# A change to a kernel

A Trainium2 kernel in raw Bass. Each change is traced through the code before it is run; then its result is given, and at the end why.

## The inputs

From the reference program:

~~~python
D_MODEL = 1024
BATCH = 1
SEQ = 256
DEPTH = 2
HEAD_DIM = 64
D_MIX = D_MODEL
SSM_WIDTH = D_MIX // 4
SSM_CH = 16
SSM_GROUPS = SSM_WIDTH // SSM_CH
SSM_STATE = 64
ATTN_HEADS = (D_MIX - SSM_WIDTH) // (2 * HEAD_DIM)
MLA_HEADS = ATTN_HEADS
MLA_NOPE = HEAD_DIM
MLA_ROPE = HEAD_DIM // 2
MLA_V = HEAD_DIM
MLA_Q_RANK = 192
MLA_KV_RANK = 128
NSA_HEADS = ATTN_HEADS
NSA_KV_HEADS = 2
NSA_REP = NSA_HEADS // NSA_KV_HEADS
NSA_DIM = HEAD_DIM
CMP_BLOCK = 32
CMP_STRIDE = 16
SEL_BLOCK = 64
SEL_TOPN = 8
WINDOW = 256
REL_BUCKETS = 32
REL_MAX_DIST = 128
XATTN_HEADS = 4
XATTN_DIM = D_MODEL // XATTN_HEADS
MEM_TOKENS = 256
FF_DENSE = 2816
N_EXPERTS = 8
TOP_K = 2
FF_EXPERT = 3584
Q_BLOCK = 128
ROPE_THETA = 10000.0
EPS = 1e-6
NEG_INF = -1e30
FORCE = 1e9
N_DENSE = (DEPTH + 1) // 2
N_MOE = DEPTH // 2
MLA_WIDTH = MLA_HEADS * MLA_V
NSA_WIDTH = NSA_HEADS * NSA_DIM
IN_COLS = sum(IN_SPLITS)
kernel_name = "hymba_s5_mla_nsa_moe_trunk"
~~~

The reference program's inputs, by name, type and shape:

~~~text
x: float32 [1, 256, 1024]
mem: float32 [1, 256, 1024]
w_in: float32 [2, 1024, 1778]
w_out: float32 [2, 1024, 1024]
mix_norm: float32 [2, 1024]
out_norm: float32 [2, 1024]
ssm_a_re: float32 [2, 16, 64]
ssm_a_im: float32 [2, 16, 64]
ssm_b_re: float32 [2, 16, 64, 16]
ssm_b_im: float32 [2, 16, 64, 16]
ssm_c_re: float32 [2, 16, 16, 64]
ssm_c_im: float32 [2, 16, 16, 64]
ssm_d: float32 [2, 256]
ssm_log_dt: float32 [2, 16]
ssm_w_glu: float32 [2, 256, 256]
mla_q_norm: float32 [2, 192]
mla_w_uq: float32 [2, 192, 576]
mla_kv_norm: float32 [2, 128]
mla_w_ukv: float32 [2, 128, 768]
nsa_cmp_pe: float32 [2, 2, 32, 64]
nsa_cmp_w1: float32 [2, 2, 2048, 64]
nsa_cmp_w2: float32 [2, 2, 64, 64]
rel_bias: float32 [32, 6]
xattn_norm: float32 [2, 1024]
mem_norm: float32 [2, 1024]
xattn_wq: float32 [2, 1024, 1024]
xattn_wkv: float32 [2, 1024, 2048]
xattn_wo: float32 [2, 1024, 1024]
ffn_norm: float32 [2, 1024]
dense_w_gate: float32 [1, 1024, 2816]
dense_w_up: float32 [1, 1024, 2816]
dense_w_down: float32 [1, 2816, 1024]
moe_router: float32 [1, 1024, 8]
moe_w_gate: float32 [1, 8, 1024, 3584]
moe_w_up: float32 [1, 8, 1024, 3584]
moe_w_down: float32 [1, 8, 3584, 1024]
final_norm: float32 [1024]
~~~

## The kernel

This version passes the check below. Parts that the changes do not touch are left out, as marked.

~~~python
import math
from contextlib import ExitStack
import concourse.bass as bass
from concourse import mybir
import numpy as np
ALU = mybir.AluOpType
ACT = mybir.ActivationFunctionType
AX = mybir.AxisListType
F32 = mybir.dt.float32
F32R = mybir.dt.float32r
U32 = mybir.dt.uint32
I32 = mybir.dt.int32
P = 128
D = 1024
KD = D // P
T = 256
TT = T // P
# ... lines 18 to 25 left out
XH = 4
# ... lines 27 to 33 left out
RING = 6
SLOT = 2048
COMMON = 27
DENSE_CHUNKS = 3 * DENSE_PIECES
MOE_CHUNKS = 3 * MOE_PIECES
LAYER_CHUNKS = COMMON + DENSE_CHUNKS
assert LAYER_CHUNKS % RING == 0 and MOE_CHUNKS % RING == 0
CHUNKS = LAYER_CHUNKS + COMMON + NE * MOE_CHUNKS
MOE_FIRST = LAYER_CHUNKS + COMMON
# ... lines 43 to 49 left out
C_MIX, C_OUT, C_XN, C_MEM, C_FFN = 0, 8, 16, 24, 32
# ... lines 51 to 60 left out
JOBS = []
def _job(name, eng, chunk=None):
    JOBS.append((name, eng, chunk))
for _i in range(4):
    _job(f"hT{_i}", "dve")
for _i, (_n, _e) in enumerate((("u", "act"), ("zA", "act"), ("zB", "act"), ("q0", "dve"), ("q1", "dve"))):
# ... lines 67 to 81 left out
for _i in range(LEAD):
    _job(f"s{_i}", "dve")
for _i in range(HEADS):
    if _i + LEAD < HEADS:
        _job(f"s{_i + LEAD}", "dve")
    if _i in MEMK:
        _job(f"mk{MEMK[_i]}", "act", 7 + MEMK[_i])
    if _i in STATES:
# ... lines 90 to 97 left out
for _i in range(4):
    _job(f"yT{_i}", "dve")
for _i in range(2):
    _job(f"wo{_i}_0", "dve")
# ... lines 102 to 112 stand in the diff
        _job(f"xp{_i + 1}", "dve")
    _job(f"xo{_i}", "dve")
# ... lines 115 to 122 stand in the diff
PLAIN = [j[0] for j in JOBS if j[2] is None]
INDEX_STEPS = 18
# ... lines 125 to 136 left out
def trunk(nc, x, mem, weights, lparams, consts, onehot, relb, fgain, out, scratch, routed, expert_out, mem_cols):
    with ExitStack() as ctx:
# ... lines 139 to 144 left out
        def sem(name):
            return ctx.enter_context(nc.semaphore(name))
        ring = sb("ring", [P, RING, SLOT])
        attn = sb("attn", [P, 3 * SLOT])
        h = sb("h", [P, TT, D])
        row = sb("row", [P, TT, D])
        col = sb("col", [P, KD, T])
# ... lines 152 to 171 left out
        small = sb("small", [P, 512])
# ... lines 173 to 183 left out
        upper = over("upper", [P, 3, SLOT], "attn")
        lower = over("lower", [P, RING, SLOT], "ring")
        colu = over("colu", [P, KD, T], "xv")
        coll = over("coll", [P, KD, T], "xk")
        xeu = [over("xeu0", [P, KD, P], "xk"), over("xeu1", [P, KD, P], "col")]
        xel = [over("xel0", [P, KD, P], "g"), over("xel1", [P, KD, P], "col", KD * P)]
        htu = over("htu", [P, 2, 512], "big", 1024)
        htl = over("htl", [P, 2, 512], "pt")
        colr = over("colr", [P, KD, T], "col")
        memr = over("memr", [P, KD, T], "memraw")
        xor = over("xor", [P, KD, T], "big", KD * T)
# ... lines 195 to 204 left out
        ident = cs("ident")
# ... lines 206 to 208 left out
        half = cs("half")
        cols = lpv("cols")
# ... lines 211 to 231 left out
        w1f = lpv("w1")
# ... lines 233 to 239 left out
        xq = big[:, 0, :, :]
        xo = big[:, 1, :, :]
        ss = small[:, 0:8]
        rstd = small[:, 8:16]
# ... lines 244 to 254 left out
        ssh = small[:, 436:440]
        banks = [ctx.enter_context(nc.psum_tensor(f"bank{i}", [P, 512], F32)) for i in range(8)]
        ob = [banks[5], banks[6]]
        yb = banks[7]
        landed = [sem(f"landed{i}") for i in range(RING)]
        weights_used = sem("weights_used")
# ... lines 261 to 274 left out
        act_drained = lsem("act_drained")
        dve_drained = lsem("dve_drained")
# ... lines 277 to 280 left out
        ss_ready = lsem("ss_ready")
        rstd_ready = lsem("rstd_ready")
        z_ready = lsem("z_ready")
        scan_ready = lsem("scan_ready")
        ar1 = sem("ar1")
# ... lines 286 to 288 left out
        row_ready = lsem("row_ready")
# ... lines 290 to 307 left out
        gu_done = sem("gu_done")
# ... lines 309 to 316 stand in the diff
        hT_done = sem("hT_done")
        ffn_added = sem("ffn_added")
# ... lines 319 to 322 left out
        moe = [ExpertPass(moe_sems, i) for i in range(2)]
# ... lines 324 to 332 left out
        def bank(name):
            return banks[index(name) % ROT]
        def wait_free(eng, l, name):
# ... lines 336 to 338 left out
            old, by, _ = JOBS[n]
            eng.wait_ge(act_drained[l] if by == "act" else dve_drained[l], DRAINS[by].index(old) + 1)
        def wait_tile(eng, l, name):
            c = JOBS[index(name)][2]
            if c is None:
                eng.wait_ge(mm_done[l], PLAIN.index(name) + 1)
            else:
                eng.wait_ge(weights_used, l * LAYER_CHUNKS + RING + c + 1)
        def wait_drained(eng, l, name):
            by = JOBS[index(name)][1]
            eng.wait_ge(act_drained[l] if by == "act" else dve_drained[l], DRAINS[by].index(name) + 1)
        def kv_group(i):
            return (i % NH) // 3
        def f32(ap):
            return ap.bitcast(F32)
        def split_product(pe, to, x_up, x_lo, w_up, w_lo, start, stop):
            pe.matmul(to, x_up, w_up, start=start, stop=False, skip_group_check=True)
            pe.matmul(to, x_up, w_lo, start=False, stop=False, skip_group_check=True)
            return pe.matmul(to, x_lo, w_up, start=False, stop=stop, skip_group_check=True)
# ... lines 358 to 363 left out
        def layer_chunk_upper(act, l, c):
            act.wait_ge(landed[c % RING], 16 * (LAYER_CHUNKS // RING * l + c // RING + 1))
            if c >= 2:
# ... lines 367 to 403 stand in the diff
                        ins.then_inc(gu_done, 1)
                ins.then_inc(weights_used, 1)
            def turn(i, n):
                pe.wait_ge(hid_done, TT * n + TT)
# ... lines 408 to 426 stand in the diff
                part(i + 1, 0, n + 1)
# ... lines 428 to 435 stand in the diff
            with pe.Fori(1, (DENSE_PIECES - 1) // 2) as r:
# ... lines 437 to 441 left out
            pe.wait_ge(weights_used, RING + LAYER_CHUNKS)
        lg = bigf[:, 3072:3088].rearrange("p (t e) -> p t e", t=TT)
# ... lines 444 to 449 left out
        wd = bigf[:, 3168:3176]
        router = cs("router")
# ... lines 452 to 461 stand in the diff
            pe.matmul(banks[6][:, 0:8], before, sel[:, 0, :], start=True, stop=True)
            pe.matmul(banks[6][:, 8:16], before, sel[:, 1, :], start=True, stop=False)
            pe.matmul(banks[6][:, 8:16], ones, sel[:, 0, :], start=False, stop=True)
            pe.matmul(banks[6][:, 16:24], ones, sel[:, 0, :], start=True, stop=False)
            pe.matmul(banks[6][:, 16:24], ones, sel[:, 1, :], start=False, stop=True).then_inc(route_pe, 1)
            pe.wait_ge(route, 2)
# ... lines 468 to 481 left out
        N = MOE_PIECES
# ... lines 483 to 489 stand in the diff
                    w = slice(k * 512, (k + 1) * 512)
                    kk = 4 * half + k
                    ins = split_product(pe, banks[i % 2][:, :], xeu[buf][:, kk, :], xel[buf][:, kk, :], up[:, w], lo[:, w],
                                        half == 0 and k == 0, half == 1 and k == 3)
                ins.then_inc(used, 1)
# ... lines 495 to 499 left out
            def down(i, g, start=False, stop=False, final=False):
                up, lo = operands(3 * i + 2 if final else 3 * i + 4, 3 * g + (3 if final else 5))
                pe.wait_ge(m["ht"], m.at("ht", g + 1))
                for f in range(2):
                    x = slice(f * P, (f + 1) * P)
                    for nn in range(2):
                        w = slice(f * 1024 + nn * 512, f * 1024 + (nn + 1) * 512)
                        ins = split_product(pe, banks[3 + nn][:, :], htu[:, i % 2, x], htl[:, i % 2, x], up[:, w], lo[:, w],
# ... lines 508 to 513 stand in the diff
                        ins = pe.matmul(banks[5 + k // 4][:, (k % 4) * P:(k % 4 + 1) * P], row[:, t, k * P:(k + 1) * P], oh[:, t, :],
# ... lines 515 to 560 left out
            gather_first()
# ... lines 562 to 568 stand in the diff
                    ins = split_product(pe, banks[0][:, :], xeu[0][:, kk, :], xel[0][:, kk, :], up[:, w], lo[:, w],
                                        half == 0 and k == 0, half == 1 and k == 3)
                ins.then_inc(used, 1)
# ... lines 572 to 574 left out
            expert(NE - 2, 0, NE // 2)
# ... lines 576 to 587 stand in the diff
                    else:
# ... lines 589 to 600 stand in the diff
                silu(i + 1, n + 1)
# ... lines 602 to 609 stand in the diff
            up(4)
            step(0, 0)
            step(1, 1)
            with act.Fori(1, (DENSE_PIECES - 1) // 2 - 1) as r:
                step(0, 2 * r, r)
                step(1, 2 * r + 1, r)
            step(DENSE_PIECES - 3, DENSE_PIECES - 3)
            step(DENSE_PIECES - 2, DENSE_PIECES - 2, chunks=1)
            copy_units(DENSE_PIECES - 1, DENSE_PIECES - 1)
        def moe_act(act, m, used, base, land, first, features):
# ... lines 620 to 626 stand in the diff
            def copy_units(i, g):
                act.wait_ge(m["htr"], m.at("htr", g + 1))
                act.activation(htu[:, i % 2, 0:256], banks[2][:, 0:256], ACT.Copy).then_inc(m["ht_up"], 1)
            def copy_onehot():
                act.wait_ge(m["oh_t"], m.at("oh_t", 1))
                act.activation(ohT, banks[7][:, 0:256], ACT.Copy).then_inc(m["oh"], 1)
            def gathered(e, buf):
                act.wait_ge(m["gathered"], m.at("gathered", e + 1))
                for k in range(KD):
                    act.activation(xeu[buf][:, k, :], banks[5 + k // 4][:, (k % 4) * P:(k % 4 + 1) * P], ACT.Copy,
                                   scale=cols[:, C_FFN + k:C_FFN + k + 1]).then_inc(m["xe_up"], 1)
            def expert_rows(e, chunks):
                act.wait_ge(used, base + chunks)
# ... lines 640 to 651 left out
            def expert(e, buf, more=True):
# ... lines 653 to 662 left out
                else:
                    copy_onehot()
                    step(0, e, N - 2, c=3 * (N - 2) + 5, chunks=1)
# ... lines 666 to 671 stand in the diff
            up(2, 0)
# ... lines 673 to 676 left out
            with act.Fori(0, NE // 2 - 1) as pair:
                expert(2 * pair, 0)
# ... lines 679 to 685 stand in the diff
                for t in range(TT):
# ... lines 687 to 696 stand in the diff
                product(i + 1, n + 1)
# ... lines 698 to 710 stand in the diff
            low(4)
# ... lines 712 to 719 left out
            for c in range(2):
                layer_chunk_lower(dve, 1, c)
            dve.wait_ge(weights_used, RING + LAYER_CHUNKS)
# ... lines 723 to 729 stand in the diff
                n[0] += 1
# ... lines 731 to 737 stand in the diff
                    link(dve.max_index(idx[:, :], eight[:, 0:8], lg[:, t, :]))
                    if choice is oh1:
# ... lines 740 to 751 left out
            link(dve.tensor_copy(cnt, banks[6][:, 16:24]))
# ... lines 753 to 758 stand in the diff
            link(dve.tensor_scalar(wd[:, 2:4], wd[:, 0:2], 1.0, None, ALU.add))
            link(dve.reciprocal(wd[:, 2:4], wd[:, 2:4]))
# ... lines 761 to 764 left out
        def moe_dve(dve, m, tile, first, routing):
# ... lines 766 to 770 left out
            def gathered(e, buf):
                for k in range(KD):
                    if k % 4 == 0:
                        dve.wait_ge(m["xe_up"], m.at("xe_up", KD * e + k + 4))
# ... lines 775 to 777 left out
            def low(c, e, n=0):
                lower_part(dve, first, c, m["upper"], m.at("upper", MOE_CHUNKS * e + c + 1 + n), m["split"])
# ... lines 780 to 821 left out
            def add_last():
                dve.wait_ge(m["merged"], m.at("merged", 4))
                for t in range(TT):
                    for nn in range(2):
                        q = 2 * t + nn
                        dve.wait_ge(m["scat"], m.at("scat", q + 1))
                        hs = h[:, t, nn * 512:(nn + 1) * 512]
# ... lines 829 to 837 stand in the diff
            low(3, 0)
            low(4, 0)
# ... lines 840 to 846 left out
        def moe_pool(pool, m, tile):
            places = cs("iota")[:, tile * P:(tile + 1) * P]
            n = [0]
            def link(ins):
                n[0] += 1
                ins.then_inc(m["index"], 1)
                pool.wait_ge(m["index"], m.at("index", n[0]))
# ... lines 854 to 859 stand in the diff
            pool.tensor_tensor(choice[:, :, 1, :], sel, oh1, ALU.subtract)
            link(pool.tensor_scalar(base8, iota8, float(P), -float(P) * tile, ALU.mult, ALU.add))
# ... lines 862 to 942 left out
        def _(pe):
# ... lines 944 to 956 left out
            def transpose_rows(stage, src=row, tiles=range(4)):
                for i in tiles:
                    for t in range(TT):
                        turn_blocks(stage, src, (i,), t)
# ... lines 961 to 963 left out
            def features_out(name, c, x_up, x_lo, stage=None):
                up, lo = split_chunk(c)
                wait_free(pe, l, name)
                for m in range(2):
                    for k in range(KD):
                        if stage and m == 0 and k % 2 == 0:
                            wait_drained(pe, l, f"{stage}T{k // 2}")
                        w = slice(k * 256 + m * P, k * 256 + (m + 1) * P)
                        ins = split_product(pe, bank(name)[:, m * T:(m + 1) * T], up[:, w], lo[:, w],
                                            x_up[:, k, :], x_lo[:, k, :], k == 0, k == KD - 1)
                finish(name, ins)
# ... lines 975 to 1024 left out
            for l in range(L):
# ... lines 1026 to 1193 left out
                pe.wait_ge(row_ready[l], 4)
                transpose_rows("y")
                wait_drained(pe, l, "yT3")
                tokens_out("wo0", 15, colr, xor)
# ... lines 1198 to 1204 stand in the diff
                        for m in range(2):
# ... lines 1206 to 1216 stand in the diff
                    for kt in range(2):
                        for t in range(TT):
# ... lines 1219 to 1222 left out
                for i in range(XH):
# ... lines 1224 to 1227 left out
                    for m in range(2):
                        for kt in range(2):
                            a = i * 256 + m * P
# ... lines 1231 to 1249 stand in the diff
            with pe.If(v == 1):
                moe_pe(pe, moe[1], weights_used, CHUNKS)
# ... lines 1252 to 1254 left out
        def _(act):
            A = act.activation
            seq = [0]
            def link(ins):
                seq[0] += 1
                ins.then_inc(act_seq, 1)
                act.wait_ge(act_seq, seq[0])
            def drained(ins):
                ins.then_inc(act_drained[l], 1)
# ... lines 1264 to 1277 stand in the diff
                    for k in range(2):
                        kk = 2 * i + k
                        ins = A(to[:, kk, :], bank(f"{stage}T{i}")[:, k * T:(k + 1) * T], ACT.Copy,
                                scale=cols[:, gain + kk:gain + kk + 1])
                    ins.then_inc(tr_upper[l], 1)
            act.wait_ge(p_pool, 1)
            for t in range(TT):
                A(row[:, t, :], row[:, t, :], ACT.Copy, scale=rstd[:, 6 + t:7 + t]).then_inc(p_act, 1)
            for i in range(4):
# ... lines 1287 to 1289 left out
                A(memraw[:, 2 * i:2 * i + 2, :], banks[i][:, :], ACT.Copy).then_inc(p_act, 1)
            for l in range(L):
# ... lines 1292 to 1388 left out
                def memory_values(m):
                    for t in range(TT):
                        wait_tile(act, l, f"mv{m}_{t}")
                        drained(A(xv[:, t, m * 512:(m + 1) * 512], bank(f"mv{m}_{t}")[:, :], ACT.Copy))
# ... lines 1393 to 1397 left out
                drained(A(pt[:, 0, :], bank("gl")[:, :], ACT.Tanh, scale=0.5))
                layer_chunk_upper(act, l, MEM_VALUES + 3)
                act.wait_ge(rstd_ready[l], 3)
                for t in range(TT):
                    for s, (a, n) in enumerate(((0, 256), (256, 384), (640, 384))):
                        ins = A(row[:, t, a:a + n], row[:, t, a:a + n], ACT.Copy, scale=rstd[:, 2 * s + t:2 * s + t + 1])
                    ins.then_inc(row_ready[l], 1)
# ... lines 1405 to 1407 left out
                for c in range(16, 21):
# ... lines 1409 to 1415 stand in the diff
                    for t in range(TT):
# ... lines 1417 to 1449 stand in the diff
                moe_act(act, moe[1], weights_used, RING + CHUNKS, landed, CHUNKS, lambda: None)
            with act.Else():
                act.nop()
            act.wait_ge(f_pool, 1)
            for t in range(TT):
                A(row[:, t, :], h[:, t, :], ACT.Copy, scale=rstd[:, t:t + 1]).then_inc(f_act, 1)
        @block.vector
        def _(dve):
            seq = [0]
            def link(ins):
                seq[0] += 1
                ins.then_inc(dve_seq, 1)
                dve.wait_ge(dve_seq, seq[0])
            def drained(ins):
                ins.then_inc(dve_drained[l], 1)
            def settled(name):
                dve.wait_ge(dve_drained[l], DRAINS["dve"].index(name) + 1)
            def tt(out, a, b, op):
                return dve.tensor_tensor(out, a, b, op)
            def squares(src, junk, to):
                return dve.tensor_tensor_reduce(junk, src, src, 1.0, 0.0, ALU.mult, ALU.add, to)
            def mean_eps(a, n, width):
                return dve.tensor_scalar(ss[:, a:a + n], ss[:, a:a + n], 1.0 / width, EPS, ALU.mult, ALU.add)
            def transposes_lower(stage, to, gain, n, tiles=range(4), up=colr):
                for i in tiles:
                    dve.wait_ge(tr_upper[l], n + i + 1)
                    for k in range(2):
                        kk = 2 * i + k
                        ins = dve.scalar_tensor_tensor(to[:, kk, :], bank(f"{stage}T{i}")[:, k * T:(k + 1) * T],
                                                       cols[:, gain + kk:gain + kk + 1], f32(up[:, kk, :]),
                                                       ALU.mult, ALU.subtract)
                    drained(ins)
# ... lines 1482 to 1488 left out
            def scale_rows(n):
                dve.wait_ge(rstd_ready[l], n)
                dve.tensor_scalar(row[:, 1, :], h[:, 1, :], rstd[:, 1:2], None, ALU.mult).then_inc(row_ready[l], 1)
# ... lines 1492 to 1509 left out
            for l in range(L):
# ... lines 1511 to 1725 left out
                for c in range(2):
                    dve.scalar_tensor_tensor(uT[:, c, :], uT[:, c, :], cols[:, C_D + c:C_D + c + 1], yb[:, c * T:(c + 1) * T],
                                             ALU.mult, ALU.add).then_inc(ys_pre[l], 1)
# ... lines 1729 to 1732 left out
                drained(dve.scalar_tensor_tensor(y3, pt[:, 0, :].rearrange("p (t n) -> p t n", t=2), 1.0, bank("yr")[:, :].rearrange("p (t n) -> p t n", t=2),
# ... lines 1734 to 1740 left out
                mean_eps(0, 2, 256)
# ... lines 1742 to 1747 stand in the diff
                            layer_chunk_lower(dve, l, c)
                        for t in range(TT):
                            wait_tile(dve, l, f"{stage}{n}_{t}")
                            hs = h[:, t, n * 512:(n + 1) * 512]
                            drained(tt(hs, hs, bank(f"{stage}{n}_{t}")[:, :], ALU.add))
                            settled(f"{stage}{n}_{t}")
                            ins = squares(hs, w1f[:, t * D + n * 512:t * D + (n + 1) * 512], ssh[:, 2 * n + t:2 * n + t + 1])
                    link(ins)
                    link(tt(ss[:, 0:2], ssh[:, 0:2], ssh[:, 2:4], ALU.add))
                    mean_eps(0, 2, D).then_inc(ss_ready[l], 1)
                transposes_lower("y", xor, C_OUT, 4)
                layer_chunk_lower(dve, l, 16)
                add_to_h("wo", ((17,), (18, 19)))
# ... lines 1761 to 1768 stand in the diff
                    dve.tensor_scalar(xnm[:, 2 * i:2 * i + 2], xmx[:, 2 * i:2 * i + 2], -0.0625, None,
                                      ALU.mult).then_inc(xmax_ready[l], 1)
                def over_sums(i):
                    wait_drained(dve, l, f"xs{i}")
                    link(dve.reciprocal(xri[:, 2 * i:2 * i + 2], xsum[:, 2 * i:2 * i + 2]))
                    for t in range(TT):
                        p = xprob[:, i % 3, t * T:(t + 1) * T]
                        ins = dve.tensor_scalar(p, p, xri[:, 2 * i + t:2 * i + t + 1], None, ALU.mult)
                    ins.then_inc(xprob_ready[l], 1)
                def probabilities_drain(i):
                    wait_tile(dve, l, f"xp{i}")
# ... lines 1780 to 1794 stand in the diff
                    if i + 1 < XH:
                        probabilities_drain(i + 1)
                    if i == 0:
                        layer_chunk_lower(dve, l, 24)
# ... lines 1799 to 1810 stand in the diff
                moe_dve(dve, moe[1], 1, CHUNKS, lambda: None)
            with dve.Else():
                dve.nop()
            for t in range(TT):
                squares(h[:, t, :], bigf[:, t * D:(t + 1) * D], ss[:, t:t + 1]).then_inc(f_dve, 1)
            dve.wait_ge(f_dve, 2)
            mean_eps(0, 2, D).then_inc(f_dve, 1)
            dve.wait_ge(fg_landed, 16)
            for t in range(TT):
                dve.wait_ge(f_act, t + 1)
                tt(row[:, t, :], row[:, t, :], fg, ALU.mult).then_inc(final_ready, 1)
        @block.gpsimd
        def _(pool):
            seq = [0]
            def link(ins):
                seq[0] += 1
                ins.then_inc(pool_seq, 1)
                pool.wait_ge(pool_seq, seq[0])
            def tt(out, a, b, op):
                return pool.tensor_tensor(out, a, b, op)
# ... lines 1831 to 1837 left out
            for l in range(L):
# ... lines 1839 to 1870 left out
                pool.wait_ge(ss_ready[l], 3)
                power(0, 6, rstd_ready[l])
                pool.wait_ge(ss_ready[l], 4)
                power(0, 2, rstd_ready[l])
                pool.wait_ge(ss_ready[l], 5)
# ... lines 1876 to 1881 stand in the diff
                    pool.memset(gz, 0.0).then_inc(p_pool, 1)
                    pool.wait_ge(p_pool, 2)
                    pool.dma_start(routed[0:NE * P, :].rearrange("(e p) n -> p e n", p=P),
                                   gz.unsqueeze(1).broadcast_to([P, NE, D])).then_inc(zeroed, 16)
# ... lines 1886 to 1888 left out
                else:
                    pool.dma_start(fg, fgain.broadcast_to([P, D])).then_inc(fg_landed, 16)
# ... lines 1891 to 1958 left out
        for now, after in zip(flat, flat[1:]):
# ... lines 1960 to 2061 left out
~~~

## The check

Each version is built for the chip and then run in the instruction-level simulator with its race detector on. The run must end, and the outputs must be finite and agree with the reference within bounds. A version can fail by a data race, a semaphore race, a deadlock, NaN or inf, wrong values, a read of memory that it has not written, or a refusal by the build. The simulator fills memory that was never written with NaN and refuses most reads of bytes that still belong to an earlier tile. The race detector takes semaphore waits and drains, with what follows from them, as order. Queue order serves between TensorE's matmuls and transposes, except in the row-tile case below; on another engine it does not order a compute instruction's write after an earlier compute instruction's read, whatever the distance. It also counts as data races, when nothing orders them, two engines on one PSUM bank and 32-partition quadrant, reads included; two matmuls from different row tiles of one tiling mode into one bank and quadrant; and two Pool instructions in which different Q7 cores both read or both write the same 16 partitions, the cores being counted from each operand's start partition. A wait on an engine's compute instruction covers its earlier compute instructions. Most reads of SBUF or PSUM bytes last written under another tensor's name are refused, padding included.

## Change 1, to the kernel above

~~~diff
--- before.py
+++ after.py
@@ -102,11 +102,10 @@
     _job(f"wo{_i}_1", "dve", 16 + 2 * _i)
 for _i in range(4):
     _job(f"xT{_i}", "dve")
+for _i in range(4):
+    _job(f"xq{_i}", "act", 19 + _i)
 for _i in range(XH):
-    _job(f"xq{_i}", "act", 19 + _i)
-    if _i:
-        _job(f"xs{_i - 1}", "act")
-_job(f"xs{XH - 1}", "act")
+    _job(f"xs{_i}", "act")
 _job("xp0", "dve")
 for _i in range(XH):
     if _i + 1 < XH:
@@ -115,8 +114,8 @@
 for _i in range(2):
     _job(f"xw{_i}_0", "dve")
     _job(f"xw{_i}_1", "dve", 24 + 2 * _i)
-for _i in range(4):
-    _job(f"fT{_i}", "act")
+    for _k in range(2):
+        _job(f"fT{2 * _i + _k}", "dve")
 NAMES = [j[0] for j in JOBS]
 assert len(set(NAMES)) == len(NAMES)
 DRAINS = {e: [j[0] for j in JOBS if j[1] == e] for e in ("act", "dve")}
@@ -309,8 +308,6 @@
         upper_done = sem("upper_done")
         split_done = sem("split_done")
         units_upper = sem("units_upper")
-        col_up = sem("col_up")
-        col_split = sem("col_split")
         silu_done = sem("silu_done")
         hid_done = sem("hid_done")
         hT_tr = sem("hT_tr")
@@ -367,37 +364,41 @@
                 before = c - 1 if c == MEM_FIRST else c - 2
                 act.wait_ge(weights_used, l * LAYER_CHUNKS + RING + before + 1)
             elif l:
-                act.wait_ge(weights_used, RING + LAYER_CHUNKS - 2)
+                act.wait_ge(weights_used, RING + LAYER_CHUNKS - 2 + c)
             act.activation(upper_slot(c), ring[:, c % RING, :], ACT.Copy).then_inc(wt_upper[l], 1)
         def layer_chunk_lower(dve, l, c):
             dve.wait_ge(wt_upper[l], c + 1)
             dve.tensor_tensor(lower[:, c % RING, :], ring[:, c % RING, :], f32(upper_slot(c)), ALU.subtract).then_inc(wt_split[l], 1)
         hr = bigf[:, 0:1024].rearrange("p (b t n) -> p b t n", b=2, t=TT)
         gs = bigf[:, 2048:3072].rearrange("p (b t n) -> p b t n", b=2, t=TT)
+        def third(q):
+            return (q + 2) % 3
         def upper_part(act, land, first, c, turns, used, base, done):
             q = first + c
             act.wait_ge(land[q % RING], 16 * (q // RING + 1 + turns))
             if base is not None:
                 act.wait_ge(used, base)
-            act.activation(upper[:, q % 3, :], ring[:, q % RING, :], ACT.Copy).then_inc(done, 1)
+            act.activation(upper[:, third(q), :], ring[:, q % RING, :], ACT.Copy).then_inc(done, 1)
         def lower_part(dve, first, c, up, count, done):
             q = first + c
             dve.wait_ge(up, count)
-            dve.tensor_tensor(lower[:, q % RING, :], ring[:, q % RING, :], f32(upper[:, q % 3, :]), ALU.subtract).then_inc(done, 1)
-        def dense_pe(pe):
+            dve.tensor_tensor(lower[:, q % RING, :], ring[:, q % RING, :], f32(upper[:, third(q), :]), ALU.subtract).then_inc(done, 1)
+        def dense_pe(pe, last_rows, last_columns):
             f0 = COMMON
             def part(i, half, n):
                 c = half if i == 0 and n is None else 3 * i - 1 + half
                 q = f0 + c
                 pe.wait_ge(split_done, c + 1 if n is None else 3 * n + half)
-                up, lo = upper[:, q % 3, :], lower[:, q % RING, :]
+                up, lo = upper[:, third(q), :], lower[:, q % RING, :]
                 for t in range(TT):
                     if half == 0 and n is not None:
                         pe.wait_ge(hid_done, TT * (n - 1) + t + 1)
+                    if half == 0 and n is None and t == 1:
+                        last_rows()
                     for k in range(4):
                         x = slice(t * P, (t + 1) * P)
                         kk = 4 * half + k
-                        ins = split_product(pe, banks[t][:, :], colu[:, kk, x], coll[:, kk, x],
+                        ins = split_product(pe, banks[5 + t][:, :], colu[:, kk, x], coll[:, kk, x],
                                             up[:, k * 512:(k + 1) * 512], lo[:, k * 512:(k + 1) * 512],
                                             half == 0 and k == 0, half == 1 and k == 3)
                     if half == 1 and t == 0:
@@ -408,19 +409,19 @@
                 for f in range(2):
                     for t in range(TT):
                         c = f * T + t * P
-                        ins = pe.transpose(banks[2][:, c:c + P], hr[:, i % 2, t, f * P:(f + 1) * P], ident)
+                        ins = pe.transpose(banks[7][:, c:c + P], hr[:, i % 2, t, f * P:(f + 1) * P], ident)
                 ins.then_inc(hT_tr, 1)
             def down(i, n, start=False, last=False):
                 q = f0 + (3 * i + 2 if last else 3 * i + 4)
                 pe.wait_ge(split_done, 3 * n + (3 if last else 5))
                 pe.wait_ge(hT_done, n + 1)
-                up, lo = upper[:, q % 3, :], lower[:, q % RING, :]
+                up, lo = upper[:, third(q), :], lower[:, q % RING, :]
                 for f in range(2):
                     for t in range(TT):
                         x = slice(f * T + t * P, f * T + (t + 1) * P)
                         for nn in range(2):
                             w = slice(f * 1024 + nn * 512, f * 1024 + (nn + 1) * 512)
-                            ins = split_product(pe, banks[3 + 2 * t + nn][:, :], htu[:, i % 2, x], htl[:, i % 2, x],
+                            ins = split_product(pe, banks[2 * t + nn][:, :], htu[:, i % 2, x], htl[:, i % 2, x],
                                                 up[:, w], lo[:, w], start and f == 0, last and f == 1)
                 ins.then_inc(weights_used, 1)
             def step(i, n, start=False):
@@ -428,8 +429,8 @@
                 turn(i, n)
                 part(i + 1, 1, n + 1)
                 down(i, n, start)
-            pe.wait_ge(col_split, 4)
             part(0, 0, None)
+            last_columns()
             part(0, 1, None)
             step(0, 0, True)
             step(1, 1)
@@ -452,10 +453,14 @@
         iota8 = cs("iota8")
         before = cs("before")
         ones = cs("ones")
-        def route_on_pe(pe):
-            for t in range(TT):
-                for k in range(KD):
-                    ins = pe.matmul(banks[7][:, t * 8:(t + 1) * 8], col[:, k, t * P:(t + 1) * P], router[:, k * 8:(k + 1) * 8],
+        def route_on_pe(pe, last_rows, last_columns):
+            for k in range(KD):
+                if k == KD // 4:
+                    last_rows()
+                if k == KD // 2:
+                    last_columns()
+                for t in range(TT):
+                    ins = pe.matmul(banks[(7, 5)[t]][:, 0:8], col[:, k, t * P:(t + 1) * P], router[:, k * 8:(k + 1) * 8],
                                     start=(k == 0), stop=(k == KD - 1))
             ins.then_inc(route_pe, 1)
             pe.wait_ge(route, 1)
@@ -483,7 +488,7 @@
         def moe_pe(pe, m, used, first):
             def operands(c, count):
                 pe.wait_ge(m["split"], m.at("split", count))
-                return upper[:, (first + c) % 3, :], lower[:, (first + c) % RING, :]
+                return upper[:, third(first + c), :], lower[:, (first + c) % RING, :]
             def part(i, half, buf, count):
                 up, lo = operands(3 * i - 1 + half, count)
                 for k in range(4):
@@ -508,6 +513,7 @@
                                             start and f == 0, stop and f == 1)
                 ins.then_inc(used, 1)
             def gather_first():
+                pe.wait_ge(row_ready[1], 8)
                 pe.wait_ge(m["onehot"], m.at("onehot", 1))
                 for k in range(KD):
                     for t in range(TT):
@@ -562,7 +568,7 @@
             pe.wait_ge(m["xe"], m.at("xe", 1))
             for half in range(2):
                 pe.wait_ge(m["split"], m.at("split", half + 1))
-                up, lo = upper[:, (first + half) % 3, :], lower[:, (first + half) % RING, :]
+                up, lo = upper[:, third(first + half), :], lower[:, (first + half) % RING, :]
                 for k in range(4):
                     w = slice(k * 512, (k + 1) * 512)
                     kk = 4 * half + k
@@ -576,12 +582,16 @@
             expert(NE - 1, 1)
             scatter_last()
             pe.wait_ge(m["added"], m.at("added", 4))
-        def dense_act(act, features):
+        def dense_act(act, first_features, last_features):
             def up(c, r=0):
                 first = c < 3 and isinstance(r, int)
-                upper_part(act, landed, COMMON, c, r, weights_used, RING + COMMON if first else RING + COMMON + c - 2 + 6 * r,
-                           upper_done)
+                if first and c == 0:
+                    wait_tile(act, 0, "xp3")
+                upper_part(act, landed, COMMON, c, r, weights_used,
+                           (None if c == 0 else RING + COMMON) if first else RING + COMMON + c - 2 + 6 * r, upper_done)
             def silu(i, n):
+                if isinstance(n, int) and n == 0:
+                    act.wait_ge(rstd_ready[0], 5)
                 for t in range(TT):
                     if t == 0:
                         act.wait_ge(gu_done, n + 1)
@@ -589,12 +599,13 @@
                         act.wait_ge(weights_used, RING + COMMON + (2 if isinstance(n, int) and n == 0 else 3 * n + 1))
                     if not (isinstance(n, int) and n == 0):
                         act.wait_ge(hid_done, TT * (n - 1) + t + 1)
-                    act.activation(gs[:, i % 2, t, :], banks[t][:, 0:256], ACT.Silu).then_inc(silu_done, 1)
+                    act.activation(gs[:, i % 2, t, :], banks[5 + t][:, 0:256], ACT.Silu,
+                                   scale=rstd[:, t:t + 1]).then_inc(silu_done, 1)
             def copy_units(i, n):
                 act.wait_ge(hT_tr, n + 1)
                 if not (isinstance(n, int) and n < 2):
                     act.wait_ge(weights_used, RING + COMMON + 3 * n - 1)
-                act.activation(htu[:, i % 2, :], banks[2][:, :], ACT.Copy).then_inc(units_upper, 1)
+                act.activation(htu[:, i % 2, :], banks[7][:, :], ACT.Copy).then_inc(units_upper, 1)
             def step(i, n, r=0, chunks=3):
                 copy_units(i, n)
                 up(3 * i + 5, r)
@@ -602,8 +613,9 @@
                 for c in range(1, chunks):
                     up(3 * i + 5 + c, r)
             up(0)
+            first_features()
             up(1)
-            features()
+            last_features()
             up(2)
             silu(0, 0)
             up(3)
@@ -620,7 +632,8 @@
             def up(c, e, r=0):
                 free = base + MOE_CHUNKS * e + c - 2 + 6 * r
                 upper_part(act, land, first, c, e * (MOE_CHUNKS // RING) + r, used,
-                           base if isinstance(e, int) and isinstance(r, int) and e == 0 and c < 3 else free, m["upper"])
+                           (None if c == 0 else base) if isinstance(e, int) and isinstance(r, int) and e == 0 and c < 3 else free,
+                           m["upper"])
             def silu(i, g):
                 act.wait_ge(used, base + (2 if isinstance(g, int) and g == 0 else 3 * g + 1))
                 act.activation(gs[:, i % 2, 0, :], banks[i % 2][:, 0:256], ACT.Silu).then_inc(m["silu"], 1)
@@ -666,6 +679,10 @@
                     copy_units(1, N * e + N - 1)
                     expert_rows(e, MOE_CHUNKS * e + MOE_CHUNKS)
             act.sem_inc(m["y"], 1)
+            if first == MOE_FIRST:
+                wait_tile(act, 1, "xp3")
+            else:
+                act.wait_ge(used, base)
             up(0, 0)
             up(1, 0)
             features()
@@ -679,7 +696,7 @@
                 expert(2 * pair + 1, 1)
             expert(NE - 2, 0)
             expert(NE - 1, 1, more=False)
-        def dense_dve(dve):
+        def dense_dve(dve, last_half):
             def low(c, n=0):
                 lower_part(dve, COMMON, c, upper_done, c + 1 + n, split_done)
             def product(i, n):
@@ -687,10 +704,11 @@
                     dve.wait_ge(silu_done, TT * n + t + 1)
                     if t == 0 and not (isinstance(n, int) and n < 2):
                         dve.wait_ge(hT_tr, n - 1)
-                    dve.tensor_tensor(hr[:, i % 2, t, :], gs[:, i % 2, t, :], banks[t][:, 256:512], ALU.mult).then_inc(hid_done, 1)
+                    dve.scalar_tensor_tensor(hr[:, i % 2, t, :], banks[5 + t][:, 256:512], rstd[:, t:t + 1], gs[:, i % 2, t, :],
+                                             ALU.mult, ALU.mult).then_inc(hid_done, 1)
             def units(i, n):
                 dve.wait_ge(units_upper, n + 1)
-                dve.tensor_tensor(htl[:, i % 2, :], banks[2][:, :], f32(htu[:, i % 2, :]), ALU.subtract).then_inc(hT_done, 1)
+                dve.tensor_tensor(htl[:, i % 2, :], banks[7][:, :], f32(htu[:, i % 2, :]), ALU.subtract).then_inc(hT_done, 1)
             def step(i, n, r=0, chunks=3):
                 units(i, n)
                 low(3 * i + 5, 6 * r)
@@ -698,13 +716,7 @@
                 for c in range(1, chunks):
                     low(3 * i + 5 + c, 6 * r)
             low(0)
-            low(1)
-            for k in range(4):
-                x, u, w = (y[:, 2 * k:2 * k + 2, :] for y in (col, colu, coll))
-                dve.wait_ge(act_drained[0], len(DRAINS["act"]) - 3 + k)
-                dve.tensor_copy(u, x).then_inc(col_up, 1)
-                dve.wait_ge(col_up, k + 1)
-                dve.tensor_tensor(w, x, f32(u), ALU.subtract).then_inc(col_split, 1)
+            last_half(low)
             low(2)
             product(0, 0)
             low(3)
@@ -723,7 +735,7 @@
             for t in range(TT):
                 for n in range(2):
                     hs = h[:, t, n * 512:(n + 1) * 512]
-                    dve.tensor_tensor(hs, hs, banks[3 + 2 * t + n][:, :], ALU.add).then_inc(ffn_added, 1)
+                    dve.tensor_tensor(hs, hs, banks[2 * t + n][:, :], ALU.add).then_inc(ffn_added, 1)
         def route_on_dve(dve):
             n = [0]
             def link(ins):
@@ -731,7 +743,8 @@
                 ins.then_inc(ar1, 1)
                 dve.wait_ge(ar1, n[0])
             dve.wait_ge(route_pe, 1)
-            link(dve.tensor_copy(lg, banks[7][:, 0:16].rearrange("p (t e) -> p t e", t=TT)))
+            for t in range(TT):
+                link(dve.tensor_copy(lg[:, t, :], banks[(7, 5)[t]][:, 0:8]))
             for t in range(TT):
                 for choice in (oh1, sel):
                     link(dve.max(eight[:, 0:8], lg[:, t, :]))
@@ -753,6 +766,8 @@
             dve.tensor_copy(eight[:, 9:10], cnt[:, 0:1]).then_inc(route, 1)
             link(dve.tensor_reduce(eight[:, 10:11], cnt, AX.X, ALU.max))
             dve.tensor_scalar(flag[0:1, 0:1], eight[0:1, 10:11], float(P) + 0.5, None, ALU.is_gt).then_inc(flag_ready, 1)
+            dve.wait_ge(rstd_ready[1], 5)
+            link(dve.tensor_tensor(wd[:, 0:2], wd[:, 0:2], rstd[:, 0:2], ALU.mult))
             dve.wait_ge(flag_ready, 1)
             dve.tensor_copy(eight[:, 11:12], eight[:, 10:11]).then_inc(route, 1)
             dve.wait_ge(route, 4)
@@ -829,9 +844,9 @@
                         dve.scalar_tensor_tensor(hs, banks[(5, 6, 7, 2)[q]][:, :], comb[:, t, NE - 1:NE], hs,
                                                  ALU.mult, ALU.add).then_inc(m["added"], 1)
             low(0, 0)
-            low(1, 0)
             routing()
             onehot_first()
+            low(1, 0)
             low(2, 0)
             gathered(0, 0)
             product(0, 0)
@@ -854,6 +869,7 @@
             def load(e):
                 pool.dma_start(xr[:, e % 2, :], routed[e * P:(e + 1) * P, :]).then_inc(m[f"rows{e % 2}"], 16)
             pool.sem_inc(m["ye_free"], 1)
+            pool.wait_ge(row_ready[1], 8)
             pool.wait_ge(m["onehot"], m.at("onehot", 1))
             pool.tensor_scalar(over8, rank, float(P) - 0.5, None, ALU.is_lt if tile else ALU.is_ge)
             pool.tensor_copy(choice[:, :, 0, :], oh1)
@@ -1198,7 +1214,9 @@
                 tokens_out("wo1", 17, colr, xor)
                 pe.wait_ge(row_ready[l], 6)
                 transpose_rows("x")
-                def memory_scores(i):
+                for i in range(XH):
+                    features_out(f"xq{i}", 19 + i, colr, xor, "x" if i == 0 else None)
+                for i in range(XH):
                     wait_drained(pe, l, f"xq{i}")
                     wait_free(pe, l, f"xs{i}")
                     for t in range(TT):
@@ -1206,11 +1224,6 @@
                             ins = mm(bank(f"xs{i}")[:, t * T:(t + 1) * T], xq[:, 2 * i + m, t * P:(t + 1) * P], xk[:, 2 * i + m, :],
                                      start=(m == 0), stop=(m == 1))
                     finish(f"xs{i}", ins)
-                for i in range(XH):
-                    features_out(f"xq{i}", 19 + i, colr, xor, "x" if i == 0 else None)
-                    if i:
-                        memory_scores(i - 1)
-                memory_scores(XH - 1)
                 def turn_probabilities(i):
                     pe.wait_ge(xprob_ready[l], i + 1)
                     wait_free(pe, l, f"xp{i}")
@@ -1231,19 +1244,24 @@
                             ins = mm(bank(f"xo{i}")[:, m * T:(m + 1) * T], xv[:, kt, a:a + P], pt[:, i % 2, kt * T:(kt + 1) * T],
                                      start=(kt == 0), stop=(kt == 1))
                     finish(f"xo{i}", ins)
-                wait_drained(pe, l, "xo1")
-                tokens_out("xw0", 23, xor, colr, (0,))
                 wait_drained(pe, l, "xo3")
-                tokens_out("xw0", 23, xor, colr, (1,))
-                tokens_out("xw1", 25, xor, colr)
-                pe.wait_ge(row_ready[l], 8)
-                transpose_rows("f")
-                pe.wait_ge(act_drained[l], len(DRAINS["act"]))
-                pe.wait_ge(dve_drained[l], len(DRAINS["dve"]))
+                tokens_out("xw0", 23, xor, colr)
+                tokens_out("xw1", 25, xor, colr, (0,))
+                wait_drained(pe, l, "xw0_1")
+                transpose_rows("f", h, (0, 1))
+                tokens_out("xw1", 25, xor, colr, (1,))
+                def last_rows():
+                    wait_drained(pe, l, "xw1_1")
+                    transpose_rows("f", h, (2, 3))
+                def last_columns():
+                    pe.wait_ge(act_drained[l], len(DRAINS["act"]))
+                    pe.wait_ge(dve_drained[l], len(DRAINS["dve"]))
                 if l == 0:
-                    dense_pe(pe)
+                    wait_drained(pe, l, "fT1")
+                    dense_pe(pe, last_rows, last_columns)
                 else:
-                    route_on_pe(pe)
+                    wait_drained(pe, l, "fT1")
+                    route_on_pe(pe, last_rows, last_columns)
                     moe_pe(pe, moe[0], weights_used, MOE_FIRST)
             pe.wait_ge(flag_again, 1)
             v = pe.value_load(flag[0:1, 0:1], min_val=0, max_val=1)
@@ -1264,14 +1282,6 @@
             def scale_rows(n):
                 act.wait_ge(rstd_ready[l], n)
                 A(row[:, 0, :], h[:, 0, :], ACT.Copy, scale=rstd[:, 0:1]).then_inc(row_ready[l], 1)
-            def drain_transposes(l, stage, gain):
-                for i in range(4):
-                    wait_tile(act, l, f"{stage}T{i}")
-                    b = bank(f"{stage}T{i}")
-                    for k in range(2):
-                        kk = 2 * i + k
-                        ins = A(col[:, kk, :], b[:, k * T:(k + 1) * T], ACT.Copy, scale=cols[:, gain + kk:gain + kk + 1])
-                    drained(ins)
             def transposes_upper(l, stage, gain, tiles=range(4), to=colr):
                 for i in tiles:
                     wait_tile(act, l, f"{stage}T{i}")
@@ -1409,7 +1419,12 @@
                     layer_chunk_upper(act, l, c)
                 scale_rows(4)
                 transposes_upper(l, "x", C_XN)
-                def softmax(i):
+                for i in range(XH):
+                    wait_tile(act, l, f"xq{i}")
+                    drained(A(xq[:, 2 * i:2 * i + 2, :], bank(f"xq{i}")[:, :], ACT.Copy))
+                    if i < 3:
+                        layer_chunk_upper(act, l, 21 + i)
+                for i in range(XH):
                     act.wait_ge(xmax_ready[l], i + 1)
                     if i == 3:
                         wait_tile(act, l, "xp0")
@@ -1417,33 +1432,28 @@
                         ins = A(xprob[:, i % 3, t * T:(t + 1) * T], bank(f"xs{i}")[:, t * T:(t + 1) * T], ACT.Exp,
                                 bias=xnm[:, 2 * i + t:2 * i + t + 1], scale=0.0625, accum_out=xsum[:, 2 * i + t:2 * i + t + 1])
                     drained(ins)
-                for i in range(XH):
-                    wait_tile(act, l, f"xq{i}")
-                    drained(A(xq[:, 2 * i:2 * i + 2, :], bank(f"xq{i}")[:, :], ACT.Copy))
-                    if i < 3:
-                        layer_chunk_upper(act, l, 21 + i)
-                    if i:
-                        softmax(i - 1)
-                softmax(XH - 1)
                 layer_chunk_upper(act, l, 24)
                 for i in range(XH):
                     wait_tile(act, l, f"xo{i}")
                     A(xor[:, 2 * i:2 * i + 2, :], bank(f"xo{i}")[:, :], ACT.Copy).then_inc(tr_upper[l], 1)
                 layer_chunk_upper(act, l, 25)
                 layer_chunk_upper(act, l, 26)
-                def features():
-                    scale_rows(5)
-                    drain_transposes(l, "f", C_FFN)
-                def features_and_weights():
-                    features()
+                def first_features():
+                    transposes_upper(l, "f", C_FFN, (0, 1), colu)
+                def last_features():
+                    transposes_upper(l, "f", C_FFN, (2, 3), colu)
+                def rows_and_weights():
+                    act.wait_ge(rstd_ready[l], 5)
+                    for t in range(TT):
+                        A(row[:, t, :], h[:, t, :], ACT.Copy, scale=rstd[:, t:t + 1]).then_inc(row_ready[l], 1)
                     act.wait_ge(route, 3)
                     A(wd[:, 0:2], wd[:, 0:2], ACT.Exp).then_inc(route, 1)
                 if l == 0:
-                    dense_act(act, features)
+                    dense_act(act, first_features, last_features)
                     layer_chunk_upper(act, 1, 0)
                     layer_chunk_upper(act, 1, 1)
                 else:
-                    moe_act(act, moe[0], weights_used, RING + MOE_FIRST, landed, MOE_FIRST, features_and_weights)
+                    moe_act(act, moe[0], weights_used, RING + MOE_FIRST, landed, MOE_FIRST, rows_and_weights)
             act.wait_ge(flag_again, 1)
             v = act.value_load(flag[0:1, 0:1], min_val=0, max_val=1)
             with act.If(v == 1):
@@ -1742,6 +1752,17 @@
                 mean_eps(2, 4, 384).then_inc(ss_ready[l], 1)
                 layer_chunk_lower(dve, l, MEM_VALUES + 3)
                 layer_chunk_lower(dve, l, 15)
+                def add_half(stage, n, t):
+                    wait_tile(dve, l, f"{stage}{n}_{t}")
+                    hs = h[:, t, n * 512:(n + 1) * 512]
+                    drained(tt(hs, hs, bank(f"{stage}{n}_{t}")[:, :], ALU.add))
+                def half_squares(stage, n, t):
+                    settled(f"{stage}{n}_{t}")
+                    hs = h[:, t, n * 512:(n + 1) * 512]
+                    return squares(hs, w1f[:, t * D + n * 512:t * D + (n + 1) * 512], ssh[:, 2 * n + t:2 * n + t + 1])
+                def row_mean():
+                    link(tt(ss[:, 0:2], ssh[:, 0:2], ssh[:, 2:4], ALU.add))
+                    mean_eps(0, 2, D).then_inc(ss_ready[l], 1)
                 def add_to_h(stage, chunks):
                     for n in range(2):
                         for c in chunks[n]:
@@ -1761,8 +1782,9 @@
                 scale_rows(4)
                 layer_chunk_lower(dve, l, 20)
                 transposes_lower("x", xor, C_XN, 8)
-                layer_chunk_lower(dve, l, 21)
-                def memory_max(i):
+                for c in (21, 22, 23):
+                    layer_chunk_lower(dve, l, c)
+                for i in range(XH):
                     wait_tile(dve, l, f"xs{i}")
                     link(dve.tensor_reduce(xmx[:, 2 * i:2 * i + 2], bank(f"xs{i}")[:, :].rearrange("p (t n) -> p t n", t=2),
                                            AX.X, ALU.max))
@@ -1780,15 +1802,8 @@
                     if i >= 2:
                         wait_tile(dve, l, f"xo{i - 2}")
                     drained(dve.tensor_copy(pt[:, i % 2, :], bank(f"xp{i}")[:, :]))
-                memory_max(0)
-                layer_chunk_lower(dve, l, 22)
-                memory_max(1)
-                layer_chunk_lower(dve, l, 23)
-                over_sums(0)
-                memory_max(2)
-                over_sums(1)
-                memory_max(3)
-                over_sums(2)
+                for i in range(3):
+                    over_sums(i)
                 probabilities_drain(0)
                 over_sums(3)
                 for i in range(XH):
@@ -1799,12 +1814,39 @@
                     dve.wait_ge(tr_upper[l], 12 + i + 1)
                     drained(dve.tensor_tensor(colr[:, 2 * i:2 * i + 2, :].rearrange("p k n -> p (k n)"), bank(f"xo{i}")[:, :],
                                               f32(xor[:, 2 * i:2 * i + 2, :]).rearrange("p k n -> p (k n)"), ALU.subtract))
-                add_to_h("xw", ((25,), (26,)))
-                scale_rows(5)
+                layer_chunk_lower(dve, l, 25)
+                for t in range(TT):
+                    add_half("xw", 0, t)
+                for t in range(TT):
+                    half_squares("xw", 0, t)
+                layer_chunk_lower(dve, l, 26)
+                def feature_columns(tiles):
+                    if l == 0:
+                        transposes_lower("f", coll, C_FFN, 16, tiles, colu)
+                        return
+                    for i in tiles:
+                        wait_tile(dve, l, f"fT{i}")
+                        for k in range(2):
+                            kk = 2 * i + k
+                            ins = dve.tensor_scalar(col[:, kk, :], bank(f"fT{i}")[:, k * T:(k + 1) * T],
+                                                    cols[:, C_FFN + kk:C_FFN + kk + 1], None, ALU.mult)
+                        drained(ins)
+                def last_half(low):
+                    feature_columns((0, 1))
+                    add_half("xw", 1, 0)
+                    half_squares("xw", 1, 0)
+                    add_half("xw", 1, 1)
+                    low(1)
+                    feature_columns((2, 3))
+                    link(half_squares("xw", 1, 1))
+                    row_mean()
+                def routing():
+                    last_half(lambda c: None)
+                    route_on_dve(dve)
                 if l == 0:
-                    dense_dve(dve)
+                    dense_dve(dve, last_half)
                 else:
-                    moe_dve(dve, moe[0], 0, MOE_FIRST, lambda: route_on_dve(dve))
+                    moe_dve(dve, moe[0], 0, MOE_FIRST, routing)
             dve.sem_inc(flag_again, 1)
             v = dve.value_load(flag[0:1, 0:1], min_val=0, max_val=1)
             with dve.If(v == 1):
@@ -1876,6 +1918,7 @@
                 power(0, 2, rstd_ready[l])
                 if l == 0:
                     pool.wait_ge(act_drained[l], len(DRAINS["act"]))
+                    pool.wait_ge(dve_drained[l], len(DRAINS["dve"]))
                     pool.dma_start(lp[:, :], lparams[1]).then_inc(next_lp_landed, 16)
                     pool.dma_start(memrawf, mem_cols).then_inc(mem_back, 16)
                     gz = g[:, :, :, :].rearrange("p a b n -> p (a b n)")
~~~

### Trace

1. Diff in order.
   - Job table: four `xq`, then four `xs`; `fT0`,`fT1` follow `xw0_*`, `fT2`,`fT3` follow `xw1_*`, all four drained by "dve".
   - `col_up`, `col_split` removed.
   - `layer_chunk_upper` for layer 1, c<2: count gains `+ c`.
   - `third(q)=(q+2)%3` picks the `upper` slot.
   - Dense: gate/up in banks 5,6, transposes in 7, down in 0..3; callbacks `last_rows`, `last_columns`; `rstd` moves into Silu's scale and the product.
   - Router: logits in banks 7 and 5, k outermost; `wd` is multiplied by `rstd`.
   - MoE: slot 2 is filled early, `row_ready[1] >= 8` is added on PE and Pool, `low(1,0)` follows the routing.
   - PE transposes `h` rather than `row`; DVE gets `add_half`, `half_squares`, `row_mean`, `last_half`; Pool waits on `dve_drained`.

2. Do job order and drain order agree? DVE runs `add_half("xw",0,0)`, `(0,1)`, then `feature_columns((0,1))`, `add_half` 1_0, 1_1, then `feature_columns((2,3))`. The list reads xw0_0, xw0_1, fT0, fT1, xw1_0, xw1_1, fT2, fT3. ACT drains xq0..3, then xs0..3. Both agree.

3. PE issues `tokens_out("xw1",25,xor,colr,(0,))`, then fT0 and fT1, then `(1,)`. Its body is left out. The removed code ran `(0,)` after only `xo1` and `(1,)` after `xo3`, so the tuple selects halves of the contraction: columns 0..3, then 4..7. The xw1 tiles therefore finish in the second half, after fT0 and fT1, and `PLAIN` order holds.

4. Suspicion: in layer 1 `feature_columns((0,1))` writes `col[:,0..3]`, the bytes of `colr`, while xw1 still runs. Does that race? `wait_tile(dve, l, "fT0")` covers PE instructions before fT0, the first half among them. The second half reads only `colr[:,4..7]`. fT2 and fT3 are issued after it, so the writes of `col[:,4..7]` also follow the reads. Layer 0 writes `colu` (xv) and `coll` (xk) instead, after fT tiles that come later than every xo and xs matmul. The overlay is ordered.

5. Transposing `h`: fT0/fT1 need columns 0..511, and `wait_drained(pe, l, "xw0_1")` covers both row tiles. `last_rows` waits for xw1_1 before fT2/fT3. Each read has its write.

6. Bank rotation: `ROT` is left out. `ob` and `yb` hold banks 5..7, so rotating banks can be 0..4. With five, xw1_1 reuses xw0_0's bank, fT2 xw0_1's and fT3 fT0's, all drained earlier without needing the waiter. The split gate/up group sits in bank 5 while fT2/fT3 use rotating banks. The first `down` into banks 0..3 follows `last_columns`, which waits for every act and dve drain.

7. Dense start for a cycle. ACT: `up(0)` waits xp3; uppers of fT0/fT1; `up(1)` waits `RING+COMMON`, meaning chunk 26 used; uppers of fT2/fT3; `up(2)`; Silu. DVE: `low(0)`, fT0/fT1, xw1 adds, `low(1)`, fT2/fT3, squares, mean. PE: `part(0,0)` needs split 1 and fT1; its t=1 runs `last_rows`, needing only the xw1 adds. fT2/fT3 then feed ACT and DVE, `last_columns` opens, and `part(0,1)` needs split 2. Nothing earlier waits on something later. `tr_upper` is 4 for y, 8 for x, 12..16 for xo, so the `16 + i + 1` of fT agrees.

8. Slots: chunk 27 gives third 2, 28 gives 0, 29 gives 1. Slot 2 is written before all layer chunks are used, guarded by `wait_tile(act, 0, "xp3")`, which fits `xprob` living there. Placement of `xprob` and of `upper_slot` is left out. A slot is reused after chunk c-3, the count `c - 2`, still exact for any rotation by three.

9. Layer 1 chunks 0 and 1: is `-2 + c` enough? Chunks 58 and 59 now sit in slots 0 and 1. Were `upper_slot(1)` slot 1, chunk 59 would be live. The old count `-2` matches chunk 57, the last reader of `colu`/`coll`, and the `MEM_FIRST` exception suggests that early chunks live in another region. The line is unseen; the new wait is only stricter, and it cannot cycle because PE needs nothing from those chunks to finish the dense part.

10. `rstd`: Silu(0,0) waits `rstd_ready[0] >= 5`; DVE's product waits `silu_done`, so the Pool write is ordered for both. The gate becomes Silu(rstd·g) and the product takes rstd·u, the same function. One PSUM input with SBUF scalar and tensor is legal on VectorE.

11. Squares: `half_squares` for 0_0, 0_1 and 1_0 are not linked, but `link(half_squares("xw",1,1))` waits on a later DVE instruction and covers them before `ssh` is added. Their junk goes to `w1f`, inside the layer parameters. Pool refills `lp` after `dve_drained`, whose last increment precedes that final square. Does the DMA collide with it? Pool first waits `ss_ready[l] >= 5`, raised by `row_mean` after the link. ACT's reads of `cols` precede DVE's fT3 drain through `tr_upper`. Closed by those two waits.

12. Router: the t groups are interleaved under k, which would be wrong in one bank, since the Trainium skill's PSUM page says a second first-matmul clears the whole bank's written bits. Banks 7 and 5 differ, so the sums stand. `lg` is copied from both after `route_pe` and before the gather enters bank 5. A positive row scale leaves the top-2 unchanged; the difference is scaled before Exp, and `route` reaches 3 only after that linked multiply.

13. MoE ordering: ACT `up(0,0)`, `up(1,0)`, then rows after `rstd_ready[1] >= 5`, which DVE raises inside routing without `low(1,0)`. `row_ready` was 6 after x; ACT's two copies make 8, and PE and Pool both wait for it. The second pass waits `used >= base` before slot 2, and 8 already holds. No cycle.

14. Memory attention: all maxima, then `over_sums(0..2)`; softmax 3 waits xp0, which PE issues after xs3, and DVE reaches `over_sums(0)` after max 3, which needs only xs3. Chunks 21..23 are split before the maxima, and chunk 23 needs only chunk 21 used. It runs to the end.

15. Weighing: no printed line leaves an access unordered. The riskiest new access is the write of `col[:,0..3]` over `colr` in layer 1, closed by the fT0 wait standing behind xw1's first half. What remains is unseen: `upper_slot`, `ROT` and `tokens_out`. The forecast is a pass.

Verdict before the run: it passes the check (chance of passing: 77 in 100).

### Result

The version passed the check. It also gave the right result on a Trainium2 chip.

## Why change 1 passed

A near version failed with a data race:

~~~text
RaceCondition: Single-core race (core 0)
READ(small) without proper synchronization with prior op WRITE(small) which is Pool instruction #186, but this READ is only synchronized with Pool instructions through #185.
Prior Instruction I-12020 :  PL TensorTensor wait:S[ss_ready_1]>=5 out=[dt.float32@small_set+8:[[512, 128], [1, 2]]] in=[dt.float32@small_set:[[512, 128], [1, 2]], dt.float32@cst_set+976:[[1048, 128], [0, 2]]] op=AluOpType.pow  update:S[rstd_ready_1]++1
Current Instruction I-10473 : DVE TensorTensor out=[dt.float32@big_set+3168:[[4096, 128], [1, 2]]] in=[dt.float32@big_set+3168:[[4096, 128], [1, 2]], dt.float32@small_set+8:[[512, 128], [1, 2]]] op=AluOpType.mult  update:S[ar1]++1
~~~

From that version to this one:

~~~diff
--- before.py
+++ after.py
@@ -767,4 +767,5 @@
             link(dve.tensor_reduce(eight[:, 10:11], cnt, AX.X, ALU.max))
             dve.tensor_scalar(flag[0:1, 0:1], eight[0:1, 10:11], float(P) + 0.5, None, ALU.is_gt).then_inc(flag_ready, 1)
+            dve.wait_ge(rstd_ready[1], 5)
             link(dve.tensor_tensor(wd[:, 0:2], wd[:, 0:2], rstd[:, 0:2], ALU.mult))
             dve.wait_ge(flag_ready, 1)
~~~

Feature scaling by `rstd` moved out of the rows, so the router's logits are now unscaled. DVE therefore multiplies the weight differences itself: `link(dve.tensor_tensor(wd[:, 0:2], wd[:, 0:2], rstd[:, 0:2], ALU.mult))`. DVE starts the chain with `row_mean()`, which raises `ss_ready[l]`. Pool then waits `ss_ready[l] >= 5`, writes `rstd[:, 0:2]` by `power(0, 2, rstd_ready[l])` and signals. DVE's own earlier work does not prove that Pool has finished. `dve.wait_ge(rstd_ready[1], 5)`, placed before the multiply, does.

The near version lacks only that line. Its message names exactly this pair: Pool's I-12020 writes `small_set+8` (`rstd`) and updates `rstd_ready_1`. DVE's I-10473 reads `small_set+8` and multiplies `big_set+3168` (`wd`), while synchronized with Pool only through #185, not #186.

The rule comes from the check and the message: a read on one engine must follow another engine's write through a semaphore. The Trainium skill's overview agrees, since engines run in parallel and synchronize only by semaphores. A stale or partly written scale on a chip without the wait would be possible (not run). Of the other risks, the `colr` overlay is kept by `wait_tile(dve, l, f"fT{i}")`, and the split router accumulation by banks 7 and 5.

The trace in hindsight. The forecast was right, but the line that most needed naming was not named. Step 12 saw the `wd` multiply and checked it against Exp and `route`, yet never asked who orders DVE's read of `rstd` in layer 1; step 10 covers only layer 0.

Step 13 is false: "`rstd_ready[1] >= 5`, which DVE raises inside routing". Pool raises it, by `power(0, 2, rstd_ready[l])`; DVE raises `ss_ready`.

Step 6 is false in "all drained earlier without needing the waiter". With five banks `xw1_1` would start in `xw0_0`'s bank in the first half of `tokens_out("xw1", 25, xor, colr, (0,))`, which PE issues before `wait_drained(pe, l, "xw0_1")`, so that reuse needs the waiter.

Step 11 closes the refill from printed lines; step 4 closes the overlay only with step 3's reading of the unprinted `tokens_out`. Recounted: fT waits run 17 to 20, and chunks 57, 58, 59 give thirds 2, 0, 1.

Steps 3, 6, 8 and 9 rested on the unprinted `tokens_out`, `ROT`, `xprob` placement and `upper_slot`; the pass settles those doubts for the simulator.

To carry over. When a scale is moved from the data to a later use on another engine, check that the new reader waits on the semaphore of the engine that writes the scale, or on one raised after another engine's wait for it (as `silu_done` is for the dense product), even if that reader started the chain producing it.
